# A change to a kernel

A Trainium2 kernel in Tile for eight cores. Each change is traced through the code before it is run; then its result is given, and at the end why.

## The inputs

From the reference program:

~~~python
D_MODEL = 2048
BATCH = 1
SEQ = 512
DEPTH = 2
CHUNK = 64
N_META = 16
D_A = D_MODEL // 2
CONV_WIDTH = 31
H_B = 8
DH_B = D_MODEL // (2 * H_B)
D_C = D_MODEL // 8
H_IDX = 16
D_IDX = 64
TOPK_MAX = 256
Q_BLOCK = 128
N_BUCKETS = 32
MAX_DISTANCE = 128
D_MIX_EVEN = D_A + H_B * DH_B
EVEN_SPLITS = (D_A, D_A, D_A, H_B * DH_B, D_C, H_B * DH_B, H_IDX * D_IDX, D_IDX, H_IDX)
P_EVEN = sum(EVEN_SPLITS)
H_C = 16
DK_C = D_MODEL // H_C
DV_C = D_MODEL // H_C
D_REC = H_C * DK_C
N_EVEN = (DEPTH + 1) // 2
N_ODD = DEPTH // 2
RMS_EPS = 1e-6
LN_EPS = 1e-5
NEG_INF = -1e30
kernel_name = 'chunk_causal_hybrid_conv_dsa_hgrn2'
_drawn_inputs = setup_float32
def setup_float32(seed: int = 0) -> dict:
    key = jax.random.key(0)
    ks = jax.random.split(key, 20)
    nrm = lambda k, shape, s: jax.random.normal(k, shape, jnp.float32) * s
    return {
        'x': nrm(ks[0], (BATCH, SEQ, D_MODEL), 1.0),
        'meta_tokens': nrm(ks[1], (N_META, D_MODEL), 1.0),
        'norm_gain': 1.0 + nrm(ks[2], (DEPTH, D_MODEL), 0.02),
        'final_norm_gain': 1.0 + nrm(ks[3], (D_MODEL,), 0.02),
        'rel_bias_table': nrm(ks[4], (N_BUCKETS, H_B), 0.5),
        'w_in_even': nrm(ks[5], (N_EVEN, D_MODEL, P_EVEN), D_MODEL ** -0.5),
        'conv_w': nrm(ks[6], (N_EVEN, CONV_WIDTH, D_A), CONV_WIDTH ** -0.5),
        'conv_b': nrm(ks[7], (N_EVEN, D_A), 0.01),
        'conv_ln_gain': 1.0 + nrm(ks[8], (N_EVEN, D_A), 0.02),
        'conv_ln_bias': nrm(ks[9], (N_EVEN, D_A), 0.01),
        'kv_norm_gain': 1.0 + nrm(ks[10], (N_EVEN, D_C), 0.02),
        'w_uk': nrm(ks[11], (N_EVEN, H_B, D_C, DH_B), D_C ** -0.5),
        'w_uv': nrm(ks[12], (N_EVEN, H_B, D_C, DH_B), D_C ** -0.5),
        'w_out_even': nrm(ks[13], (N_EVEN, D_MIX_EVEN, D_MODEL), D_MIX_EVEN ** -0.5),
        'w_in_odd': nrm(ks[14], (N_ODD, D_MODEL, 4 * D_REC), D_MODEL ** -0.5),
        'lb_logits': nrm(ks[15], (DEPTH, D_REC), 0.1),
        'rec_norm_gain': 1.0 + nrm(ks[16], (N_ODD, D_REC), 0.02),
        'w_out_odd': nrm(ks[17], (N_ODD, D_REC, D_MODEL), D_REC ** -0.5),
    }
def setup_float32(seed=0):
    import zlib
    import numpy as np
    out = dict(_drawn_inputs(seed))
    spreads = {}
    factors = {'norm_gain': 2.893,
     'final_norm_gain': 8.64,
     'conv_b': 8.0,
     'conv_ln_gain': 31.73,
     'conv_ln_bias': 58.231,
     'kv_norm_gain': 8.0,
     'lb_logits': 8.0,
     'rec_norm_gain': 25.773}
    for name, (base, spread) in spreads.items():
        noise = np.random.default_rng([zlib.crc32(name.encode()), seed]).standard_normal(out[name].shape)
        drawn = base * np.exp(spread * noise) if base else spread * noise
        out[name] = __import__('jax').numpy.asarray(drawn.astype(out[name].dtype))
    for name, factor in factors.items():
        out[name] = (out[name] * factor).astype(out[name].dtype)
    return out
def setup_inputs():
    return {k: jnp.asarray(v).astype(jnp.bfloat16) for k, v in setup_float32(0).items()}
~~~

## The kernel

This version passes the check below. Parts that the changes do not touch are left out, as marked.

~~~python
import math
import ml_dtypes
import numpy as np
import concourse.bass as bass
from concourse import mybir
BF = mybir.dt.bfloat16
F32 = mybir.dt.float32
ALU = mybir.AluOpType
ACT = mybir.ActivationFunctionType
AX = mybir.AxisListType
T = 528
D = 2048
NJ = 66
ALLAX = ("core_a", "core_b", "hbm")
NEG = -1.0e30
MARK = -3.0e38
VLEN = 656
HALF = ((0, 272), (272, 256))
def input_shard_spec():
    return {
        "conv_w": (None, None, ALLAX),
        "conv_b": (None, ALLAX),
# ... lines 23 to 31 left out
def _bucket(rel):
    nb, max_exact = 16, 8
    ret = np.where(rel > 0, nb, 0)
    n = np.abs(rel)
    nf = np.maximum(n, 1).astype(np.float32)
    large = max_exact + (
        np.log(nf / np.float32(max_exact)) / np.float32(math.log(128 / max_exact)) * np.float32(nb - max_exact)
    ).astype(np.int32)
    large = np.minimum(large, nb - 1)
    return ret + np.where(n < max_exact, n, large)
def _chunk(t):
    return np.where(t < 16, 0, 1 + (t - 16) // 64)
class _Consts:
    def __init__(self):
        self.cols = []
        self.at = {}
        self.n = 0
    def add(self, name, a):
        full = np.zeros((128, a.shape[1]), np.float32)
        full[: a.shape[0]] = a
        self.at[name] = (self.n, a.shape[0], a.shape[1])
        self.cols.append(full)
        self.n += a.shape[1]
    def array(self):
        return np.concatenate(self.cols, 1)
def _consts():
# ... lines 58 to 63 left out
    tq = 8 * np.arange(2, 66)
    tk = (np.arange(8)[:, None] + 8 * np.arange(66)[None, :]).reshape(-1)
    b.add("causal", (_chunk(tk)[None, :] > _chunk(tq)[:, None]).astype(np.float32))
    sel = np.zeros((64, 4, 8, 16), np.float32)
    for blk in range(4):
        for jj in range(16):
            sel[16 * blk + jj, blk, :, jj] = NEG
    b.add("sel", sel.reshape(64, 512))
    s = np.arange(128)[:, None]
    t = np.arange(128)[None, :]
    for L in (64, 32, 16):
# ... lines 75 to 80 left out
    for j in range(2, 66):
        sa[j, 0, j - 2] = 1
        sa[j, 1, 64 + j - 2] = 1
    f.add("selab", sa.reshape(66, 256))
    fold = np.zeros((128, 64), np.float32)
    fold[np.arange(64), np.arange(64)] = 1
    fold[64 + np.arange(64), np.arange(64)] = 1
    f.add("fold", fold)
    f.add("mhalf", np.full((128, 8), -0.5, np.float32))
    return b, f
def kernel(tc, ins, outs):
    nc = tc.nc
    G = [list(range(8))]
    pid = nc.partition_id()
    V, S, P, PE = nc.vector, nc.scalar, nc.gpsimd, nc.tensor
    dma = nc.sync.dma_start
    out = outs[0][0]
    cb, cf = _consts()
    cb_dram = nc.inline_tensor(cb.array().astype(ml_dtypes.bfloat16), name="cst_b")
    cf_dram = nc.inline_tensor(cf.array(), name="cst_f")
    vtab = nc.dram_tensor("vtab_own", [8, VLEN], BF)
    def dbg(name, ap, shape, dt):
        if not DBG:
            return
        d = nc.dram_tensor("dbg_" + name, shape, dt)
        dma(out=d[:], in_=ap)
    x = ins["x"][0]
    meta = ins["meta_tokens"]
    w1 = ins["w_in_even"][0]
    w1v = w1.rearrange("(k p) n -> p k n", p=128)
    wiv = ins["w_in_odd"][0].rearrange("(k p) n -> p k n", p=128)
    def gather(cc_pool_dst, src, pat):
        with tc.collective(replica_groups=G, shared_outs=[cc_pool_dst], sems=1) as cc:
            inc = cc.remote_dma_broadcast_einops(cc_pool_dst, src, remote_sem=cc.sems[0], repeat=pat)
            cc.wait_inc(cc.sems[0], inc, acquire=[cc_pool_dst])
    def a2a(dst, src):
        with tc.collective(replica_groups=G, shared_outs=[dst], sems=1) as cc:
            inc = cc.remote_dma_broadcast_einops(dst, src, remote_sem=cc.sems[0], rearrange="R p S f -> S p R f")
            cc.wait_inc(cc.sems[0], inc, acquire=[dst])
# ... lines 120 to 123 left out
    def A(name, shape, dt, off):
        return ar.tile(shape, dt, name=name, offset=off)
# ... lines 126 to 129 left out
    def wide():
        return psw.tile([128, 2, 512], F32, name="wide", tag="wide")
    def one():
        return pso.tile([128, 512], F32, name="one", tag="one")
    def oneb():
        return pso.tile([128, 1024], BF, name="oneb", tag="one")
    cbt = per_p.tile([128, cb.n], BF, name="cbt")
    cft = per_p.tile([128, cf.n], F32, name="cft")
    def B(name, rows=None, lo=0, hi=None):
        o, r, n = cb.at[name]
        return cbt[: (rows or r), o + lo : o + (n if hi is None else hi)]
    def F(name, rows=None, lo=0, hi=None):
        o, r, n = cf.at[name]
        return cft[: (rows or r), o + lo : o + (n if hi is None else hi)]
    pv = per_p.tile([128, 64], F32, name="pv")
    wout1 = per_p.tile([128, 16, 256], BF, name="wout1")
    win2 = [None] * 4
    h = per_p.tile([128, 2, T], F32, name="h")
    hg = [per_p.tile([128, 2, n], BF, name=f"hg{i}") for i, (_, n) in enumerate(HALF)]
    def rstd_cols(ss, n, scale, eps, pool, nm, eng=None):
        v = pool.tile([128, 8], F32, name=nm + "_v")
        r = pool.tile([128, 8], F32, name=nm + "_r")
        (eng or V).tensor_scalar(v[:, :n], ss, scale, eps, ALU.mult, ALU.add)
        P.tensor_tensor(r[:, :n], v[:, :n], F("mhalf", hi=n), ALU.pow)
        return r
    def diag_rows(o, r, rows, pool, nm):
        dg_ = pool.tile([128, 128], F32, name=f"{nm}_dg", bufs=2)
        V.tensor_scalar(dg_[:rows, :rows], F("id", rows, hi=rows), r, None, ALU.mult)
        PE.matmul(o, F("ones", rows), dg_[:rows, :rows], start=True, stop=True)
    with tc.sbuf_pool(name="l0", bufs=1) as l0:
        warm = l0.tile([1, 8], F32, name="warm")
        V.memset(warm[:], 0.0)
        S.activation(warm[:], warm[:], ACT.Silu)
        dma(out=cbt[:, 0:256], in_=cb_dram[:, 0:256])
        xo = A("xo", [66, D], BF, 16640)
        dma(out=xo[0:2], in_=meta.rearrange("(j r) d -> r j d", r=8)[bass.ds(pid, 1)].rearrange("a j d -> (a j) d"))
        dma(out=xo[2:66], in_=x.rearrange("(j r) d -> r j d", r=8)[bass.ds(pid, 1)].rearrange("a j d -> (a j) d"))
        prow = l0.tile([64, 128], BF, name="prow")
        NP = {}
        cur = [0]
        def prm(name, ap, rows):
            NP[name] = cur[0]
            nc.scalar.dma_start(out=prow[cur[0] : cur[0] + rows], in_=ap)
            cur[0] += rows
        g0 = ins["norm_gain"]
# ... lines 175 to 182 left out
        prm("gf", ins["final_norm_gain"].rearrange("(k p) -> k p", p=128), 2)
        NP["g1"] = cur[0]
        dma(
            out=prow[cur[0] : cur[0] + 2],
            in_=g0[1].rearrange("(r k p) -> r k p", r=8, p=128)[bass.ds(pid, 1)].rearrange("a k p -> (a k) p"),
        )
        cur[0] += 2
        npar = cur[0]
        def pc(name, i=0):
            return pv[:, NP[name] + i : NP[name] + i + 1]
        xt = []
        for n in range(4):
            t_ = A(f"xt{n}", [128, D], BF, 4096 * n)
            dma(out=t_[:], in_=x[128 * n : 128 * n + 128])
            xt.append(t_)
            if n == 0:
                dma(out=cft[:], in_=cf_dram[:])
                wkw = A("wkw", [128, 16, 80], BF, 29056)
                dma(out=wkw[:], in_=w1v[:, :, 6400:6480])
        mt = A("mt", [16, D], BF, 20864)
        dma(out=mt[:], in_=meta[:, :])
        wqi = A("wqi", [128, 16, 128], BF, 41856)
        dma(out=wqi[:], in_=w1v[:, :, bass.ds(pid * 128 + 5376, 128)])
        wm = A("wm", [128, 5, 16, 128], BF, 112256)
        def load_wm(si):
            base = (0, 1024, 3072, 4352, 2048)[si]
            dma(out=wm[:, si], in_=w1v[:, :, bass.ds(pid * 128 + base, 128)])
        load_wm(0)
        load_wm(1)
        tab = l0.tile([32, 8], BF, name="tab")
        dma(out=tab[:], in_=ins["rel_bias_table"][:, :])
        dma(out=cbt[:, 256:], in_=cb_dram[:, 256:])
        pp = oneb()
        PE.transpose(pp[:, :npar], prow[:npar], B("id", npar, hi=npar))
        V.tensor_copy(pv[:, :npar], pp[:, :npar])
        xoT = l0.tile([128, 16, 66], BF, name="xoT")
        for half in range(2):
            pt = oneb()
            for k in range(8):
                PE.transpose(pt[:, 66 * k : 66 * k + 66], xo[:, 128 * (8 * half + k) : 128 * (8 * half + k) + 128], B("id", 66, hi=66))
            V.tensor_copy(xoT[:, 8 * half : 8 * half + 8].rearrange("p a b -> p (a b)"), pt[:, :528])
        junk = A("junk", [128, D], BF, 24960)
        junkv = A("junkv", [128, D], BF, 54144)
        sso = l0.tile([128, 8], F32, name="sso")
        V.memset(sso[:], 1.0)
        S.activation(junk[:66], xo[:], ACT.Square, accum_out=sso[:66, 0:1])
        rso = rstd_cols(sso[:, 0:1], 1, 1.0 / D, 1e-6, l0, "rso")
        def hilo(src, n, nm, o1, o2):
            prod = A(nm + "_pr", [128, 16, n], F32, o1)
            hl = A(nm + "_hl", [128, 2, 16, n], BF, o2)
            gb = pv[:, NP["g0"] : NP["g0"] + 16].unsqueeze(2).to_broadcast([128, 16, n])
            for q in range(2):
                ks_ = slice(8 * q, 8 * q + 8)
                V.tensor_tensor(prod[:, ks_], src[:, ks_], gb[:, ks_], ALU.mult)
                S.copy(hl[:, 0, ks_], prod[:, ks_])
            for q in range(2):
                ks_ = slice(8 * q, 8 * q + 8)
                V.tensor_tensor(hl[:, 1, ks_], prod[:, ks_], hl[:, 0, ks_], ALU.subtract)
            return hl
        dg = A("cdiag", [128, 31, 128], BF, 96128)
        cwh = l0.tile([128, 31], F32, name="cwh")
        V.tensor_scalar(cwh[:], pv[:, NP["cw"] : NP["cw"] + 31], 0.5, None, ALU.mult)
        for i in range(14):
            P.tensor_scalar(dg[:, i], B("id"), cwh[:, i : i + 1], 1.0, ALU.mult, ALU.mult)
        xT = A("xT", [128, 16, T], BF, 62336)
        ss = l0.tile([128, 8], F32, name="ss")
        V.memset(ss[:], 1.0)
        def xtrans(n):
            rows, src = (128, xt[n]) if n < 4 else (16, mt)
            col = n + 1 if n < 4 else 0
            if n < 4:
                for half in range(2):
                    pt = oneb()
                    for k in range(8):
                        kk = 8 * half + k
                        PE.transpose(pt[:, 128 * k : 128 * k + 128], src[:, 128 * kk : 128 * kk + 128], B("id"))
                    dst = xT[:, 8 * half : 8 * half + 8, 16 + 128 * n : 144 + 128 * n]
                    srcv = pt[:].rearrange("p (a b) -> p a b", b=128)
                    if half == 0:
                        S.copy(dst, srcv)
                    else:
                        V.tensor_copy(dst, srcv)
            else:
                pt = oneb()
                for k in range(16):
                    PE.transpose(pt[:, 16 * k : 16 * k + 16], src[:, 128 * k : 128 * k + 128], B("id", 16, hi=16))
                V.tensor_copy(xT[:, :, 0:16], pt[:, :256].rearrange("p (a b) -> p a b", b=16))
            if n < 3 or n == 4:
                S.activation(junk[:rows], src[:rows], ACT.Square, accum_out=ss[:rows, col : col + 1])
            else:
                V.scalar_tensor_tensor(
                    junkv[:rows], src[:rows], 1.0, src[:rows], ALU.mult, ALU.mult, accum_out=ss[:rows, col : col + 1]
                )
        xtrans(0)
        wkw_hl = hilo(wkw, 80, "wkw", 31616, 36736)
        pk = one()
        for k in range(16):
            PE.matmul(pk[:66, :160], xoT[:, k], wkw_hl[:, :, k], start=(k == 0), stop=(k == 15))
        kw = l0.tile([66, 80], F32, name="kw")
        kw0 = l0.tile([66, 80], F32, name="kw0")
        kn = l0.tile([66, 64], F32, name="kn")
        khl = l0.tile([66, 2, 2, 64], BF, name="khl")
        kmine = l0.tile([128, 132], BF, name="kmine")
# ... lines 286 to 294 left out
        kall = l0.tile([128, 8, 132], BF, name="kall")
        gather(kall[:], kmine[:], "R p f -> S p R f")
        for n in range(1, 5):
            xtrans(n)
        pw = one()
        wv = kw[:, 64:80].rearrange("p (a b) -> p a b", b=2)
        wev = l0.tile([66, 2, 8], F32, name="wev")
# ... lines 302 to 304 left out
        wsg = l0.tile([128, 8], F32, name="wsg")
        wab = l0.tile([128, 8], F32, name="wab")
# ... lines 307 to 309 left out
        wqi_hl = hilo(wqi, 128, "wqi", 45952, 54144)
        pq = one()
        for hl in range(2):
            for k in range(16):
                PE.matmul(pq[:], wqi_hl[:, hl, k], xT[:, k, 16:T], start=(hl == 0 and k == 0), stop=(hl == 1 and k == 15))
        rs0 = rstd_cols(ss[:, 0:5], 5, 1.0 / D, 1e-6, l0, "rs0")
        rh0 = l0.tile([128, T], F32, name="rh0")
        pa, pb = one(), one()
        for n in range(5):
            rows = 16 if n == 0 else 128
            diag_rows(pb[:, :16] if n == 0 else pa[:, 128 * (n - 1) : 128 * n], rs0[:rows, n : n + 1], rows, l0, "rb0")
        S.copy(rh0[:, 0:16], pb[:, :16])
        S.copy(rh0[:, 16:T], pa[:])
        xn = A("xn", [128, 16, T], BF, 79232)
        def norm(k, eng):
            eng.scalar_tensor_tensor(xn[:, k], xT[:, k], pc("g0", k), rh0[:], ALU.mult, ALU.mult)
        for k in range(16):
            norm(k, V)
# ... lines 328 to 331 left out
        qrecv = A("qrecv", [128, 8, 128], BF, 2048)
# ... lines 333 to 335 left out
        for i in range(14, 31):
            V.tensor_scalar(dg[:, i], B("id"), cwh[:, i : i + 1], None, ALU.mult)
        S.copy(h[:], xT[:, bass.ds(pid * 2, 2)])
        P.memset(wm[:, 2, 0, 0:1], 0.0)
        load_wm(2)
        wc = A("wc", [128, 16, 256], BF, 104064)
        dma(out=wc[:], in_=w1v[:, :, 4096:4352])
        load_wm(3)
        load_wm(4)
        wuk = l0.tile([128, 2, 128], BF, name="wuk")
        dma(out=wuk[:], in_=ins["w_uk"][0][0].rearrange("(a p) d -> p a d", p=128))
        def project(si):
            o = wide()
            for half in range(2):
                for k in range(16):
                    PE.matmul(
                        o[:, half, :264], wm[:, si, k], xn[:, k, 264 * half : 264 * half + 264], start=(k == 0), stop=(k == 15)
                    )
            return o
        def v2(ap):
            return ap.rearrange("p (a b) -> p a b", a=2)
        ub = l0.tile([128, 30 + T], BF, name="ub")
        V.memset(ub[:, 0:30], 0.0)
        th = l0.tile([128, T], F32, name="th")
# ... lines 360 to 366 left out
        vt = l0.tile([8, VLEN], BF, name="vt")
        S.copy(vt[:, :512], pb0[:8, :512])
        S.copy(vt[:, 512:], pb1[:8, : VLEN - 512])
        dma(out=vtab[:, :], in_=vt[:])
# ... lines 371 to 374 left out
        acc = [A(f"acc{i}", [128, T], F32, 8192 + 2112 * i) for i in range(2)]
# ... lines 376 to 389 left out
        sc = wide()
        for half in range(2):
            PE.matmul(sc[:64, half, :264], F("fold"), acc[1][:, 264 * half : 264 * half + 264], start=True, stop=True)
        work = [A(f"work{i}", [64, T], F32, 16640 + 2112 * i) for i in range(2)]
        V.scalar_tensor_tensor(v2(work[0][:]), v2(B("causal")), NEG, sc[:64, :, :264], ALU.mult, ALU.add)
        dbg("work", work[0][:], [64, T], F32)
        m8 = l0.tile([64, 16, 8], F32, name="m8")
        def topk_rounds(lo, hi):
            for it in range(lo, hi):
                a, b_ = work[it % 2], work[(it + 1) % 2]
                V.max(out=m8[:, it], in_=a[:])
                V.match_replace(out=b_[:], in_to_replace=m8[:, it], in_values=a[:], imm_value=MARK)
        WB = [144 + 128 * b for b in range(4)]
        bst = [A(f"bst{b}", [128, WB[b] + 8], BF, 27200 + (0, 320, 896, 1728)[b]) for b in range(4)]
        bias = [l0.tile([128, WB[b]], BF, name=f"bias{b}") for b in range(4)]
        bstm = l0.tile([16, 24], BF, name="bstm")
        biasm = l0.tile([16, 16], BF, name="biasm")
        def vap(j0, nj, w):
            return bass.AP(vtab, 520 - 8 * j0, [[VLEN, 8], [-8, nj], [1, w]])
# ... lines 409 to 411 left out
        dma(out=bstm[:, :23], in_=vap(0, 2, 23))
        P.tensor_copy(biasm[:], bstm[:, bass.ds(7 - pid, 16)])
        wuv = l0.tile([128, 8, 2, 128], BF, name="wuv")
        for hh in range(8):
            dma(out=wuv[:, hh], in_=ins["w_uv"][0][hh].rearrange("(a p) d -> p a d", p=128))
        dma(out=wout1[:], in_=ins["w_out_even"][0].rearrange("(k p) n -> p k n", p=128))
        topk_rounds(0, 8)
        pcv = wide()
        for half in range(2):
            for i in range(31):
                PE.matmul(pcv[:, half, :264], dg[:, i], ub[:, i + 264 * half : i + 264 * half + 264], start=(i == 0), stop=(i == 30))
        uc = l0.tile([128, T], BF, name="uc")
        uq = l0.tile([128, T], BF, name="uq")
        S.activation(v2(uc[:]), pcv[:, :, :264], ACT.Identity, bias=pc("cb"))
        S.activation(uq[:], uc[:], ACT.Square)
        xon = l0.tile([128, 16, 66], BF, name="xon")
# ... lines 428 to 431 left out
        craw = l0.tile([66, 256], F32, name="craw")
        ssc = l0.tile([128, 8], F32, name="ssc")
        junk2 = l0.tile([66, 256], BF, name="junk2")
# ... lines 435 to 438 left out
        cn = l0.tile([66, 256], BF, name="cn")
        S.activation(cn[:], craw[:], ACT.Copy, scale=rsc[:66, 0:1])
        pst = one()
        stt = l0.tile([128, 10], F32, name="stt")
# ... lines 443 to 452 left out
        cmine = l0.tile([128, 132], BF, name="cmine")
# ... lines 454 to 457 left out
        call = l0.tile([128, 8, 132], BF, name="call")
        gather(call[:], cmine[:], "R p f -> S p R f")
        sta = l0.tile([128, 8, 10], F32, name="sta")
        gather(sta[:], stt[:], "R p f -> S p R f")
        qT = l0.tile([128, T], BF, name="qT")
# ... lines 463 to 468 left out
        wukT = l0.tile([128, 256], BF, name="wukT")
        S.activation(wukT[:], puk[:, :256], ACT.Copy, scale=128 ** -0.5)
        def to_send(dst, ps, fn):
            for half in range(2):
                S.activation(
                    dst[:, :, 33 * half : 33 * half + 33], ps[:, half, :264].rearrange("p (j r) -> p r j", r=8), fn
                )
# ... lines 476 to 485 left out
        ga = l0.tile([128, T], BF, name="ga")
        S.activation(v2(ga[:]), project(4)[:, :, :264], ACT.Silu)
        cT = l0.tile([128, 2, T], BF, name="cT")
# ... lines 489 to 491 left out
        cs = l0.tile([128, 5, 256], BF, name="cs")
# ... lines 493 to 498 left out
        topk_rounds(8, 16)
        nm = l0.tile([64, T], BF, name="nm")
        V.scalar_tensor_tensor(
            nm[:].rearrange("p (j r) -> p j r", r=8),
            work[0][:].rearrange("p (r j) -> p j r", r=8),
            -2.0e38,
            B("causal").rearrange("p (r j) -> p j r", r=8),
            ALU.is_gt,
            ALU.max,
        )
        dbg("nm", nm[:], [64, T], BF)
        sts = l0.tile([128, 10], F32, name="sts")
        V.tensor_reduce(sts[:], sta[:].rearrange("p r n -> p n r"), AX.X, ALU.add)
        V.tensor_scalar(sts[:], sts[:], 1.0 / 1024, None, ALU.mult)
        mu2 = l0.tile([128, 5], F32, name="mu2")
# ... lines 514 to 517 left out
        mr = l0.tile([128, 5], F32, name="mr")
# ... lines 519 to 525 left out
        lnx = l0.tile([128, T], F32, name="lnx")
        for t0, n_, bank in ((16, 512, 0), (0, 16, 1)):
# ... lines 528 to 530 left out
        lns = l0.tile([128, T], BF, name="lns")
        S.activation(lns[:], lnx[:], ACT.Silu, scale=pc("lng"), bias=pc("lnb"))
        amine = l0.tile([128, T], BF, name="amine")
# ... lines 534 to 537 left out
        for si, off in ((1, 62336), (0, 70528), (2, 41856), (3, 50048)):
# ... lines 539 to 543 left out
        dma(out=wout2[:], in_=ins["w_out_odd"][0].rearrange("(k p) n -> p k n", p=128))
# ... lines 545 to 553 left out
        for b in (-1, 0, 1, 2, 3):
# ... lines 555 to 560 left out
            for i, (s0, w) in enumerate(pieces):
# ... lines 562 to 565 left out
                if b >= 0:
                    PE.matmul(o, B("sel", lo=128 * b, hi=128 * b + 128), nm[:, s0 : s0 + w], start=False, stop=True)
            np_ = len(pieces)
            lv = wd[:rows, :np_, : pieces[0][1]]
            mx = l0.tile([128, 1], F32, name="mx", bufs=2)
            V.tensor_reduce(mx[:rows], lv, AX.XY, ALU.max, negate=True)
            pr = l0.tile([128, T], BF, name="pr", bufs=2)
            sm = l0.tile([128, 1], F32, name="sm", bufs=2)
# ... lines 574 to 576 left out
            rr = l0.tile([128, 1], F32, name="rr", bufs=2)
# ... lines 578 to 584 left out
            pT = l0.tile([128, 5, 128], BF, name="pT", bufs=2)
# ... lines 586 to 609 left out
        bmine = l0.tile([128, 8, 66], BF, name="bmine")
# ... lines 611 to 621 left out
        hsum = l0.tile([128, 2, T], BF, name="hsum")
        hall = [A(f"hall{i}", [128, 8, 2, n], BF, 112256 + 8704 * i) for i, (_, n) in enumerate(HALF)]
        TB = [[(0, 16), (16, 128), (144, 128)], [(272, 128), (400, 128)]]
        hss = [None, None]
        def y_half(i):
# ... lines 627 to 642 left out
            st = l0.tile([128, 3], F32, name=f"hst{i}")
# ... lines 644 to 653 left out
            sa_ = l0.tile([128, 8, 3], F32, name=f"hsa{i}")
            gather(sa_[:], st[:], "R p f -> S p R f")
            hss[i] = sa_
        def norm_half(i):
            t0, n = HALF[i]
            sr = l0.tile([128, 3], F32, name=f"hsr{i}")
            V.tensor_reduce(sr[:], hss[i][:].rearrange("p r n -> p n r"), AX.X, ALU.add)
            rs1 = rstd_cols(sr[:], 3, 1.0 / D, 1e-6, l0, f"rs1{i}")
            pr_ = one()
            for q, (c0, w) in enumerate(TB[i]):
                diag_rows(pr_[:, c0 - t0 : c0 - t0 + w], rs1[:w, q : q + 1], w, l0, "rh1")
            for a in range(2):
                V.scalar_tensor_tensor(hg[i][:, a], h[:, a, t0 : t0 + n], pc("g1", a), pr_[:, :n], ALU.mult, ALU.mult)
            gather(hall[i][:].rearrange("p r a b -> p r (a b)"), hg[i][:].rearrange("p a b -> p (a b)"), "R p f -> S p R f")
# ... lines 668 to 672 left out
    with tc.sbuf_pool(name="l1", bufs=1) as l1:
        lbd = l1.tile([128, 2], F32, name="lbd")
        V.tensor_tensor(lbd[:], pv[:, NP["lb"] : NP["lb"] + 2], pv[:, NP["lb"] + 2 : NP["lb"] + 4], ALU.subtract)
        lbt = l1.tile([128, 2], F32, name="lbt")
        S.activation(lbt[:], lbd[:], ACT.Tanh, scale=0.5)
        fsc = l1.tile([128, 2], F32, name="fsc")
        fbi = l1.tile([128, 2], F32, name="fbi")
        fmn = l1.tile([128, 2], F32, name="fmn")
# ... lines 681 to 684 left out
        eps = l1.tile([128, 1], F32, name="eps")
# ... lines 686 to 692 left out
        osend = [l1.tile([128, 2, 256], BF, name=f"osend{i}") for i in range(2)]
        oall = [A(f"oall{i}", [128, 8, 512], BF, 8192 * i) for i in range(2)]
        h2 = A("h2", [128, 2, 512], F32, 16640)
        sq2 = l1.tile([128, 2, 512], BF, name="sq2")
        ffs = [None, None]
        def w1t(nm, n=256, dt=F32, bufs=2, tag=None):
            if tag:
                return l1.tile([128, 2, n], dt, name=nm, tag=tag, bufs=4)
            return l1.tile([128, 2, n], dt, name=nm, bufs=bufs)
        def seg(i, si):
            t0, n = HALF[i]
            o = wide()
            for hd in range(2):
                for k in range(16):
                    PE.matmul(
                        o[:, hd, :n], win2[si][:, k, 128 * hd : 128 * hd + 128], hall[i][:, k // 2, k % 2], start=(k == 0), stop=(k == 15)
                    )
            return o[:, :, :n]
        def seg_f(i):
            t0, n = HALF[i]
            sl = slice(t0, t0 + n)
            tf = l1.tile([128, 2, 272], F32, name="tf", bufs=2)
            S.activation(tf[:, :, :n], seg(i, 1), ACT.Tanh, scale=0.5)
            ff = l1.tile([128, 2, 272], F32, name="ff", bufs=2)
            for hd in range(2):
                V.tensor_scalar(ff[:, hd, :n], tf[:, hd, :n], fsc[:, hd : hd + 1], fbi[:, hd : hd + 1], ALU.mult, ALU.add)
            V.tensor_scalar(kk_[:, :, sl], ff[:, :, :n], -1.0, 1.0, ALU.mult, ALU.add)
            ffs[i] = ff
        def seg_q(i):
            t0, n = HALF[i]
            S.activation(qq[:, :, t0 : t0 + n], seg(i, 0), ACT.Silu)
        def seg_g(i):
            t0, n = HALF[i]
            S.activation(gg[:, :, t0 : t0 + n], seg(i, 3), ACT.Silu)
        def seg_v(i):
            t0, n = HALF[i]
            for c in ((0, 1, 2) if i == 0 else (3, 4)):
                rows, c0 = (16, 0) if c == 0 else (128, 16 + 128 * (c - 1) - t0)
                pvv = one()
                for k in range(16):
                    PE.matmul(
                        pvv[:rows, :256], hall[i][:, k // 2, k % 2, c0 : c0 + rows], win2[2][:, k], start=(k == 0), stop=(k == 15)
                    )
                S.copy(vv[:rows, c], pvv[:rows, :256])
        lev = [None, None]
        car = [None, None]
        def prep(i):
# ... lines 740 to 742 left out
            E_ = P if i == 0 else V
            lf = l1.tile([128, 2, 272], F32, name="lf", bufs=2)
# ... lines 745 to 761 left out
            nb = l1.tile([128, 2, 2], F32, name="nb", bufs=2)
            dec = l1.tile([128, 2, 2], F32, name="dec", bufs=2)
# ... lines 764 to 815 left out
            if i == 0:
                km = l1.tile([128, 2, 16], BF, name="km")
                em = l1.tile([128, 2, 16], BF, name="em")
# ... lines 819 to 824 left out
        def states(i):
            lv_, qin, kst, dec = lev[i]
            chunks = [(1, 0), (2, 1)] if i == 0 else [(3, 0), (4, 1)]
            if i == 0:
# ... lines 829 to 832 left out
                kms = l1.tile([16, 256], BF, name="kms")
# ... lines 834 to 843 left out
                st_ = l1.tile([128, 256], F32, name="state", bufs=3)
# ... lines 845 to 855 left out
            for c, ci in chunks:
                s_b = l1.tile([128, 256], BF, name="s_b", bufs=3)
# ... lines 858 to 862 left out
                new = l1.tile([128, 256], F32, name="state", bufs=3)
# ... lines 864 to 869 left out
        def outputs(i, sb, chunks):
# ... lines 871 to 874 left out
            for hd in range(2):
                hs_ = slice(128 * hd, 128 * hd + 128)
                att = []
                for nm_, kt, qt in lv_:
# ... lines 879 to 882 left out
                    am = l1.tile([128, 256], BF, name=f"am_{nm_}", bufs=2)
# ... lines 884 to 897 left out
                o2 = l1.tile([128, 256], BF, name="o2", bufs=2)
# ... lines 899 to 901 left out
                lr = l1.tile([128, 256], F32, name="lr", bufs=2)
# ... lines 903 to 907 left out
        def o_gather(i):
            gather(oall[i][:], osend[i][:].rearrange("p a b -> p (a b)"), "R p f -> S p R f")
        outv = out.rearrange("(n p) (r c) -> n p r c", p=128, r=8)
        fst = [None, None]
        def y2(i):
# ... lines 913 to 928 left out
            st4 = l1.tile([128, 2], F32, name=f"st4{i}")
            S.copy(st4[:], pst4[:, :2])
            st4a = l1.tile([128, 8, 2], F32, name=f"st4a{i}")
            gather(st4a[:], st4[:], "R p f -> S p R f")
            fst[i] = st4a
        def final(i):
            st4s = l1.tile([128, 2], F32, name=f"st4s{i}")
            V.tensor_reduce(st4s[:], fst[i][:].rearrange("p r n -> p n r"), AX.X, ALU.add)
            rsf = rstd_cols(st4s[:], 2, 1.0 / D, 1e-6, l1, f"rsf{i}")
            fin = l1.tile([128, 2, 256], BF, name=f"fin{i}")
# ... lines 939 to 972 left out
DBG = False
~~~

## The check

Each version is built for the chip and then run in the instruction-level simulator with its race detector on. The run must end, and the outputs must be finite and agree with the reference within bounds. A version can fail by a data race, a semaphore race, a deadlock, NaN or inf, wrong values, a read of memory that it has not written, or a refusal by the build. The simulator fills memory that was never written with NaN and refuses most reads of bytes that still belong to an earlier tile. Tile gives a tile its slot at its first write; tiles of one tag take their slots in the order in which the code first writes them, while other ready work may be reordered; a deadlock over slots is found when the kernel is built.

## Change 1, to the kernel above

~~~diff
--- before.py
+++ after.py
@@ -63,12 +63,13 @@
     b.add("onehot", oh)
     tq = 8 * np.arange(2, 66)
     tk = (np.arange(8)[:, None] + 8 * np.arange(66)[None, :]).reshape(-1)
-    b.add("causal", (_chunk(tk)[None, :] > _chunk(tq)[:, None]).astype(np.float32))
+    caus = (_chunk(tk)[None, :] > _chunk(tq)[:, None]).astype(np.float32)
+    b.add("causal", np.concatenate([caus[:, :264], caus[:, 264:]], 0))
     sel = np.zeros((64, 4, 8, 16), np.float32)
     for blk in range(4):
         for jj in range(16):
             sel[16 * blk + jj, blk, :, jj] = NEG
-    b.add("sel", sel.reshape(64, 512))
+    b.add("sel", np.tile(sel.reshape(64, 512), (2, 1)))
     s = np.arange(128)[:, None]
     t = np.arange(128)[None, :]
     for L in (64, 32, 16):
@@ -82,10 +83,13 @@
         sa[j, 0, j - 2] = 1
         sa[j, 1, 64 + j - 2] = 1
     f.add("selab", sa.reshape(66, 256))
-    fold = np.zeros((128, 64), np.float32)
-    fold[np.arange(64), np.arange(64)] = 1
-    fold[64 + np.arange(64), np.arange(64)] = 1
-    f.add("fold", fold)
+    a64 = np.arange(64)
+    fold = np.zeros((128, 2, 128), np.float32)
+    for hf in range(2):
+        fold[a64, hf, 64 * hf + a64] = 1
+        fold[64 + a64, hf, 64 * hf + a64] = 1
+    f.add("fold", fold.reshape(128, 256))
+    f.add("swap", np.roll(np.eye(128, dtype=np.float32), 64, axis=0))
     f.add("mhalf", np.full((128, 8), -0.5, np.float32))
     return b, f
 def kernel(tc, ins, outs):
@@ -161,9 +165,6 @@
         V.memset(warm[:], 0.0)
         S.activation(warm[:], warm[:], ACT.Silu)
         dma(out=cbt[:, 0:256], in_=cb_dram[:, 0:256])
-        xo = A("xo", [66, D], BF, 16640)
-        dma(out=xo[0:2], in_=meta.rearrange("(j r) d -> r j d", r=8)[bass.ds(pid, 1)].rearrange("a j d -> (a j) d"))
-        dma(out=xo[2:66], in_=x.rearrange("(j r) d -> r j d", r=8)[bass.ds(pid, 1)].rearrange("a j d -> (a j) d"))
         prow = l0.tile([64, 128], BF, name="prow")
         NP = {}
         cur = [0]
@@ -182,68 +183,39 @@
         prm("rg", ins["rec_norm_gain"][0].rearrange("(k p) -> k p", p=128), 2)
         prm("gf", ins["final_norm_gain"].rearrange("(k p) -> k p", p=128), 2)
         NP["g1"] = cur[0]
-        dma(
-            out=prow[cur[0] : cur[0] + 2],
-            in_=g0[1].rearrange("(r k p) -> r k p", r=8, p=128)[bass.ds(pid, 1)].rearrange("a k p -> (a k) p"),
-        )
         cur[0] += 2
         npar = cur[0]
         def pc(name, i=0):
             return pv[:, NP[name] + i : NP[name] + i + 1]
-        xt = []
+        dma(
+            out=prow[NP["g1"] : NP["g1"] + 2],
+            in_=g0[1].rearrange("(r k p) -> r k p", r=8, p=128)[bass.ds(pid, 1)].rearrange("a k p -> (a k) p"),
+        )
+        xt = [A(f"xt{n}", [128, D], BF, 4096 * n) for n in range(4)]
+        mt = A("mt", [16, D], BF, 20864)
+        wqi = A("wqi", [128, 16, 128], BF, 41856)
+        wkw = A("wkw", [128, 16, 80], BF, 29056)
         for n in range(4):
-            t_ = A(f"xt{n}", [128, D], BF, 4096 * n)
-            dma(out=t_[:], in_=x[128 * n : 128 * n + 128])
-            xt.append(t_)
-            if n == 0:
-                dma(out=cft[:], in_=cf_dram[:])
-                wkw = A("wkw", [128, 16, 80], BF, 29056)
-                dma(out=wkw[:], in_=w1v[:, :, 6400:6480])
-        mt = A("mt", [16, D], BF, 20864)
+            dma(out=xt[n][:], in_=x[128 * n : 128 * n + 128])
+            if n == 1:
+                dma(out=wqi[:], in_=w1v[:, :, bass.ds(pid * 128 + 5376, 128)])
         dma(out=mt[:], in_=meta[:, :])
-        wqi = A("wqi", [128, 16, 128], BF, 41856)
-        dma(out=wqi[:], in_=w1v[:, :, bass.ds(pid * 128 + 5376, 128)])
+        dma(out=cft[:], in_=cf_dram[:])
+        xo = A("xo", [66, D], BF, 16640)
+        dma(out=xo[0:2], in_=meta.rearrange("(j r) d -> r j d", r=8)[bass.ds(pid, 1)].rearrange("a j d -> (a j) d"))
+        dma(out=xo[2:66], in_=x.rearrange("(j r) d -> r j d", r=8)[bass.ds(pid, 1)].rearrange("a j d -> (a j) d"))
+        dma(out=wkw[:], in_=w1v[:, :, 6400:6480])
         wm = A("wm", [128, 5, 16, 128], BF, 112256)
         def load_wm(si):
             base = (0, 1024, 3072, 4352, 2048)[si]
             dma(out=wm[:, si], in_=w1v[:, :, bass.ds(pid * 128 + base, 128)])
         load_wm(0)
         load_wm(1)
-        tab = l0.tile([32, 8], BF, name="tab")
-        dma(out=tab[:], in_=ins["rel_bias_table"][:, :])
-        dma(out=cbt[:, 256:], in_=cb_dram[:, 256:])
         pp = oneb()
         PE.transpose(pp[:, :npar], prow[:npar], B("id", npar, hi=npar))
         V.tensor_copy(pv[:, :npar], pp[:, :npar])
-        xoT = l0.tile([128, 16, 66], BF, name="xoT")
-        for half in range(2):
-            pt = oneb()
-            for k in range(8):
-                PE.transpose(pt[:, 66 * k : 66 * k + 66], xo[:, 128 * (8 * half + k) : 128 * (8 * half + k) + 128], B("id", 66, hi=66))
-            V.tensor_copy(xoT[:, 8 * half : 8 * half + 8].rearrange("p a b -> p (a b)"), pt[:, :528])
         junk = A("junk", [128, D], BF, 24960)
         junkv = A("junkv", [128, D], BF, 54144)
-        sso = l0.tile([128, 8], F32, name="sso")
-        V.memset(sso[:], 1.0)
-        S.activation(junk[:66], xo[:], ACT.Square, accum_out=sso[:66, 0:1])
-        rso = rstd_cols(sso[:, 0:1], 1, 1.0 / D, 1e-6, l0, "rso")
-        def hilo(src, n, nm, o1, o2):
-            prod = A(nm + "_pr", [128, 16, n], F32, o1)
-            hl = A(nm + "_hl", [128, 2, 16, n], BF, o2)
-            gb = pv[:, NP["g0"] : NP["g0"] + 16].unsqueeze(2).to_broadcast([128, 16, n])
-            for q in range(2):
-                ks_ = slice(8 * q, 8 * q + 8)
-                V.tensor_tensor(prod[:, ks_], src[:, ks_], gb[:, ks_], ALU.mult)
-                S.copy(hl[:, 0, ks_], prod[:, ks_])
-            for q in range(2):
-                ks_ = slice(8 * q, 8 * q + 8)
-                V.tensor_tensor(hl[:, 1, ks_], prod[:, ks_], hl[:, 0, ks_], ALU.subtract)
-            return hl
-        dg = A("cdiag", [128, 31, 128], BF, 96128)
-        cwh = l0.tile([128, 31], F32, name="cwh")
-        V.tensor_scalar(cwh[:], pv[:, NP["cw"] : NP["cw"] + 31], 0.5, None, ALU.mult)
-        for i in range(14):
-            P.tensor_scalar(dg[:, i], B("id"), cwh[:, i : i + 1], 1.0, ALU.mult, ALU.mult)
         xT = A("xT", [128, 16, T], BF, 62336)
         ss = l0.tile([128, 8], F32, name="ss")
         V.memset(ss[:], 1.0)
@@ -267,13 +239,52 @@
                 for k in range(16):
                     PE.transpose(pt[:, 16 * k : 16 * k + 16], src[:, 128 * k : 128 * k + 128], B("id", 16, hi=16))
                 V.tensor_copy(xT[:, :, 0:16], pt[:, :256].rearrange("p (a b) -> p a b", b=16))
-            if n < 3 or n == 4:
+            if n in (0, 2, 4):
                 S.activation(junk[:rows], src[:rows], ACT.Square, accum_out=ss[:rows, col : col + 1])
             else:
                 V.scalar_tensor_tensor(
                     junkv[:rows], src[:rows], 1.0, src[:rows], ALU.mult, ALU.mult, accum_out=ss[:rows, col : col + 1]
                 )
-        xtrans(0)
+        def hilo(src, n, nm, o1, o2):
+            prod = A(nm + "_pr", [128, 16, n], F32, o1)
+            hl = A(nm + "_hl", [128, 2, 16, n], BF, o2)
+            gb = pv[:, NP["g0"] : NP["g0"] + 16].unsqueeze(2).to_broadcast([128, 16, n])
+            for q in range(2):
+                ks_ = slice(8 * q, 8 * q + 8)
+                V.tensor_tensor(prod[:, ks_], src[:, ks_], gb[:, ks_], ALU.mult)
+                S.copy(hl[:, 0, ks_], prod[:, ks_])
+            for q in range(2):
+                ks_ = slice(8 * q, 8 * q + 8)
+                V.tensor_tensor(hl[:, 1, ks_], prod[:, ks_], hl[:, 0, ks_], ALU.subtract)
+            return hl
+        for n in range(5):
+            xtrans(n)
+        rs0 = rstd_cols(ss[:, 0:5], 5, 1.0 / D, 1e-6, l0, "rs0")
+        rh0 = l0.tile([128, T], F32, name="rh0")
+        pa, pb = one(), one()
+        for n in range(5):
+            rows = 16 if n == 0 else 128
+            diag_rows(pb[:, :16] if n == 0 else pa[:, 128 * (n - 1) : 128 * n], rs0[:rows, n : n + 1], rows, l0, "rb0")
+        S.copy(rh0[:, 0:16], pb[:, :16])
+        S.copy(rh0[:, 16:T], pa[:])
+        xn = A("xn", [128, 16, T], BF, 79232)
+        def norm(k, eng):
+            eng.scalar_tensor_tensor(xn[:, k], xT[:, k], pc("g0", k), rh0[:], ALU.mult, ALU.mult)
+        wqi_hl = hilo(wqi, 128, "wqi", 45952, 54144)
+        pq = one()
+        for hl in range(2):
+            for k in range(16):
+                PE.matmul(pq[:], wqi_hl[:, hl, k], xT[:, k, 16:T], start=(hl == 0 and k == 0), stop=(hl == 1 and k == 15))
+        xoT = l0.tile([128, 16, 66], BF, name="xoT")
+        for half in range(2):
+            pt = oneb()
+            for k in range(8):
+                PE.transpose(pt[:, 66 * k : 66 * k + 66], xo[:, 128 * (8 * half + k) : 128 * (8 * half + k) + 128], B("id", 66, hi=66))
+            V.tensor_copy(xoT[:, 8 * half : 8 * half + 8].rearrange("p a b -> p (a b)"), pt[:, :528])
+        sso = l0.tile([128, 8], F32, name="sso")
+        V.memset(sso[:], 1.0)
+        S.activation(junk[:66], xo[:], ACT.Square, accum_out=sso[:66, 0:1])
+        rso = rstd_cols(sso[:, 0:1], 1, 1.0 / D, 1e-6, l0, "rso")
         wkw_hl = hilo(wkw, 80, "wkw", 31616, 36736)
         pk = one()
         for k in range(16):
@@ -294,8 +305,6 @@
         V.tensor_copy(kmine[:], pkt[:, :132])
         kall = l0.tile([128, 8, 132], BF, name="kall")
         gather(kall[:], kmine[:], "R p f -> S p R f")
-        for n in range(1, 5):
-            xtrans(n)
         pw = one()
         wv = kw[:, 64:80].rearrange("p (a b) -> p a b", b=2)
         wev = l0.tile([66, 2, 8], F32, name="wev")
@@ -307,24 +316,18 @@
         V.tensor_scalar(wsg[:], pw[:, :8], 0.0, 2.0, ALU.is_ge, ALU.mult)
         V.tensor_scalar(wsg[:], wsg[:], -1.0, None, ALU.add)
         V.tensor_tensor(wab[:], pw[:, :8], wsg[:], ALU.mult)
-        wqi_hl = hilo(wqi, 128, "wqi", 45952, 54144)
-        pq = one()
-        for hl in range(2):
-            for k in range(16):
-                PE.matmul(pq[:], wqi_hl[:, hl, k], xT[:, k, 16:T], start=(hl == 0 and k == 0), stop=(hl == 1 and k == 15))
-        rs0 = rstd_cols(ss[:, 0:5], 5, 1.0 / D, 1e-6, l0, "rs0")
-        rh0 = l0.tile([128, T], F32, name="rh0")
-        pa, pb = one(), one()
-        for n in range(5):
-            rows = 16 if n == 0 else 128
-            diag_rows(pb[:, :16] if n == 0 else pa[:, 128 * (n - 1) : 128 * n], rs0[:rows, n : n + 1], rows, l0, "rb0")
-        S.copy(rh0[:, 0:16], pb[:, :16])
-        S.copy(rh0[:, 16:T], pa[:])
-        xn = A("xn", [128, 16, T], BF, 79232)
-        def norm(k, eng):
-            eng.scalar_tensor_tensor(xn[:, k], xT[:, k], pc("g0", k), rh0[:], ALU.mult, ALU.mult)
+        dg = A("cdiag", [128, 31, 128], BF, 96128)
+        cwh = l0.tile([128, 31], F32, name="cwh")
+        V.tensor_scalar(cwh[:], pv[:, NP["cw"] : NP["cw"] + 31], 0.5, None, ALU.mult)
+        for i in range(14):
+            P.tensor_scalar(dg[:, i], B("id"), cwh[:, i : i + 1], 1.0, ALU.mult, ALU.mult)
         for k in range(16):
-            norm(k, V)
+            if k < 12:
+                norm(k, V)
+            else:
+                xr = l0.tile([128, T], F32, name="xr", tag="tf32", bufs=2)
+                P.tensor_tensor(xr[:], xT[:, k], rh0[:], ALU.mult)
+                S.activation(xn[:, k], xr[:], ACT.Copy, scale=pc("g0", k))
         qsend = A("qsend", [128, 8, 2, 64], BF, 0)
         pqv = pq[:].rearrange("p (j r) -> p r j", r=8)
         S.copy(qsend[:, :, 0], pqv)
@@ -336,8 +339,11 @@
         for i in range(14, 31):
             V.tensor_scalar(dg[:, i], B("id"), cwh[:, i : i + 1], None, ALU.mult)
         S.copy(h[:], xT[:, bass.ds(pid * 2, 2)])
-        P.memset(wm[:, 2, 0, 0:1], 0.0)
+        S.copy(wm[:, 2, 0, 0:1], qrecv[:, 0, 0:1])
+        tab = l0.tile([32, 8], BF, name="tab")
         load_wm(2)
+        dma(out=tab[:], in_=ins["rel_bias_table"][:, :])
+        dma(out=cbt[:, 256:], in_=cb_dram[:, 256:])
         wc = A("wc", [128, 16, 256], BF, 104064)
         dma(out=wc[:], in_=w1v[:, :, 4096:4352])
         load_wm(3)
@@ -356,7 +362,7 @@
             return ap.rearrange("p (a b) -> p a b", a=2)
         ub = l0.tile([128, 30 + T], BF, name="ub")
         V.memset(ub[:, 0:30], 0.0)
-        th = l0.tile([128, T], F32, name="th")
+        th = l0.tile([128, T], F32, name="th", tag="tf32", bufs=2)
         pgv = project(0)
         pgg = project(1)
         S.activation(v2(th[:]), pgg[:, :, :264], ACT.Tanh, scale=0.5)
@@ -387,18 +393,26 @@
                 V.tensor_scalar(acc[0][:], rl[:], wsg[:, 0:1], None, ALU.mult)
             else:
                 V.scalar_tensor_tensor(acc[p % 2][:], rl[:], wsg[:, p : p + 1], acc[(p + 1) % 2][:], ALU.mult, ALU.add)
-        sc = wide()
+        sc = one()
         for half in range(2):
-            PE.matmul(sc[:64, half, :264], F("fold"), acc[1][:, 264 * half : 264 * half + 264], start=True, stop=True)
-        work = [A(f"work{i}", [64, T], F32, 16640 + 2112 * i) for i in range(2)]
-        V.scalar_tensor_tensor(v2(work[0][:]), v2(B("causal")), NEG, sc[:64, :, :264], ALU.mult, ALU.add)
-        dbg("work", work[0][:], [64, T], F32)
-        m8 = l0.tile([64, 16, 8], F32, name="m8")
+            PE.matmul(
+                sc[:, :264],
+                F("fold", lo=128 * half, hi=128 * half + 128),
+                acc[1][:, 264 * half : 264 * half + 264],
+                start=(half == 0),
+                stop=(half == 1),
+            )
+        score = A("score", [128, 264], F32, 16640)
+        work = [A(f"work{i}", [128, 264], F32, 17696 + 1056 * i) for i in range(2)]
+        V.scalar_tensor_tensor(score[:], B("causal"), NEG, sc[:, :264], ALU.mult, ALU.add)
+        m8 = l0.tile([128, 128], F32, name="m8")
         def topk_rounds(lo, hi):
             for it in range(lo, hi):
-                a, b_ = work[it % 2], work[(it + 1) % 2]
-                V.max(out=m8[:, it], in_=a[:])
-                V.match_replace(out=b_[:], in_to_replace=m8[:, it], in_values=a[:], imm_value=MARK)
+                a = work[it % 2] if it else score
+                b_ = work[(it + 1) % 2]
+                V.max(out=m8[:, 8 * it : 8 * it + 8], in_=a[:])
+                if it < 15:
+                    V.match_replace(out=b_[:], in_to_replace=m8[:, 8 * it : 8 * it + 8], in_values=a[:], imm_value=MARK)
         WB = [144 + 128 * b for b in range(4)]
         bst = [A(f"bst{b}", [128, WB[b] + 8], BF, 27200 + (0, 320, 896, 1728)[b]) for b in range(4)]
         bias = [l0.tile([128, WB[b]], BF, name=f"bias{b}") for b in range(4)]
@@ -415,7 +429,6 @@
         for hh in range(8):
             dma(out=wuv[:, hh], in_=ins["w_uv"][0][hh].rearrange("(a p) d -> p a d", p=128))
         dma(out=wout1[:], in_=ins["w_out_even"][0].rearrange("(k p) n -> p k n", p=128))
-        topk_rounds(0, 8)
         pcv = wide()
         for half in range(2):
             for i in range(31):
@@ -496,17 +509,6 @@
             for a in range(2):
                 PE.transpose(pt[:rows, 128 * a : 128 * a + 128], cT[:, a, 128 * n : 128 * n + rows], B("id"))
             S.copy(cs[:rows, n], pt[:rows, :256])
-        topk_rounds(8, 16)
-        nm = l0.tile([64, T], BF, name="nm")
-        V.scalar_tensor_tensor(
-            nm[:].rearrange("p (j r) -> p j r", r=8),
-            work[0][:].rearrange("p (r j) -> p j r", r=8),
-            -2.0e38,
-            B("causal").rearrange("p (r j) -> p j r", r=8),
-            ALU.is_gt,
-            ALU.max,
-        )
-        dbg("nm", nm[:], [64, T], BF)
         sts = l0.tile([128, 10], F32, name="sts")
         V.tensor_reduce(sts[:], sta[:].rearrange("p r n -> p n r"), AX.X, ALU.add)
         V.tensor_scalar(sts[:], sts[:], 1.0 / 1024, None, ALU.mult)
@@ -523,7 +525,7 @@
             bank = 1 if n == 0 else 0
             diag_rows(pr2[:, bank, o0 : o0 + rows], rln[:rows, n : n + 1], rows, l0, "rl0")
             diag_rows(pm2[:, bank, o0 : o0 + rows], mr[:rows, n : n + 1], rows, l0, "rm0")
-        lnx = l0.tile([128, T], F32, name="lnx")
+        lnx = l0.tile([128, T], F32, name="lnx", tag="tf32", bufs=2)
         for t0, n_, bank in ((16, 512, 0), (0, 16, 1)):
             tsl = slice(t0, t0 + n_)
             V.tensor_tensor(lnx[:, tsl], uc[:, tsl], pr2[:, bank, :n_], ALU.mult)
@@ -535,6 +537,17 @@
         aall = A("aall", [128, 8, T], BF, 79232)
         gather(aall[:], amine[:], "R p f -> S p R f")
         dbg("amine", amine[:], [128, T], BF)
+        topk_rounds(0, 16)
+        sw = one()
+        PE.matmul(sw[:, :128], F("swap"), m8[:], start=True, stop=True)
+        thr = l0.tile([128, 1], F32, name="thr")
+        cand = l0.tile([128, 128], F32, name="cand")
+        V.tensor_tensor(cand[:, 0:127], m8[:, 0:127], sw[:, 126::-1], ALU.min)
+        V.tensor_tensor(cand[:, 127:128], m8[:, 127:128], sw[:, 127:128], ALU.max)
+        V.tensor_reduce(thr[:], cand[:], AX.X, ALU.max)
+        nm = l0.tile([128, 264], BF, name="nm")
+        V.scalar_tensor_tensor(nm[:], score[:], thr[:], B("causal"), ALU.is_lt, ALU.max)
+        dbg("nm", nm[:], [128, 264], BF)
         for si, off in ((1, 62336), (0, 70528), (2, 41856), (3, 50048)):
             win2[si] = A(f"win2{si}", [128, 16, 256], BF, off)
             if si == 2:
@@ -563,8 +576,15 @@
                 for a in range(2):
                     PE.matmul(o, qpk[:, a, b if b >= 0 else 4, :rows], cT[:, a, s0 : s0 + w], start=(a == 0), stop=False)
                 PE.matmul(o, B("id", rows, hi=rows), bs[:rows, s0 : s0 + w], start=False, stop=(b < 0))
-                if b >= 0:
-                    PE.matmul(o, B("sel", lo=128 * b, hi=128 * b + 128), nm[:, s0 : s0 + w], start=False, stop=True)
+                for hf in range(2) if b >= 0 else ():
+                    hp_ = slice(64 * hf, 64 * hf + 64)
+                    PE.matmul(
+                        o.rearrange("p (j r) -> p j r", r=8)[:, :, 4 * hf : 4 * hf + 4],
+                        cbt[hp_, cb.at["sel"][0] + 128 * b : cb.at["sel"][0] + 128 * b + 128],
+                        nm[hp_].rearrange("p (r j) -> p j r", r=4)[:, s0 // 8 : (s0 + w) // 8],
+                        start=False,
+                        stop=(hf == 1),
+                    )
             np_ = len(pieces)
             lv = wd[:rows, :np_, : pieces[0][1]]
             mx = l0.tile([128, 1], F32, name="mx", bufs=2)
~~~

### Trace

1. Hunks in order.
- Consts: "causal" goes [64,528] to [128,264]; "sel" goes to 128 rows; "fold" goes 64 to 256 columns; "swap" is new, 128 F32 columns.
- Load order: `xo`, `cft`, `wkw`, `wqi`, the g1 rows of `prow`, `tab` and `cbt[:, 256:]` move later. All five `xtrans` run first, and squares 1 and 3 go to VectorE.
- `rs0`/`rh0`, `wqi_hl` and `pq` move ahead of `xoT`, `rso` and `wkw_hl`; `cdiag` moves later.
- Norms 12 to 15 become a GpSimd multiply into `xr` (tag "tf32", bufs 2) and a ScalarE scaled copy. `th` and `lnx` join that tag.
- `P.memset(wm...)` becomes `S.copy(wm[:, 2, 0, 0:1], qrecv[:, 0, 0:1])`.
- `sc` becomes one bank; `score` and `work` are [128,264] at 16640, 17696 and 18752; `m8` is [128,128].
- The 16 rounds move behind the `aall` gather; `sw`, `cand`, `thr` and a [128,264] `nm` follow.
- The attention loop's single `sel` matmul becomes two, on partitions 0-63 and 64-127.

2. Consts. `tk` has index r*66+j, so columns 0-263 hold r=0..3 and 264-527 hold r=4..7. Rows 0-63 of the new "causal" are the first half and rows 64-127 the second. `np.tile` repeats "sel" for both row halves. "swap" is an identity rolled by 64 rows, which is symmetric.

3. Are constants or parameters read before their moved loads? `cft` loads before `diag_rows` and `F("mhalf")` use it. The g1 rows are loaded before `PE.transpose(pp[:, :npar], prow[:npar], ...)`. Up to the late load of `cbt[:, 256:]`, the printed reads are all `B("id")`, which the unchanged program also takes from the early part. The positions of "id" and "onehot" are in left-out lines of `_consts`, and no printed line reads "causal" or "sel" early. `tab` is loaded after its new `tile` call; its use is in left-out lines after that.

4. Arena. `xo` occupies 16640-20736 and `mt` starts at 20864. `junkv` (54144-58240) overlaps `wqi_hl` (54144-62336). The last `junkv` write, in `xtrans(3)`, precedes the first `wqi_hl` write in the code, and nothing reads `junkv` later. `wkw_pr` ends at 36736, `wkw_hl` at 41856, and `wqi` starts there. `score` ends at 17696, `work[0]` at 18752 and `work[1]` at 19808, all over `xo`, whose last readers (the transposes and the square) come earlier. The longer life of `score` meets no printed tile: `aall` is at 79232 and `bst` at 27200. `h2` at 16640 belongs to the later pool.

5. Can PSUM slots lock? `pq` now lives across two `pt`, `pk`, `pkt` and `pw`. Its readers, the `qsend` copies, need `pq` and the bytes of `xt0`. Those are freed after `xtrans(0)`, and nothing in the printed lines makes them depend on `pk` or `pw`. No cycle shows. For "tf32", each `xr` ends at its activation, `th` ends in the left-out gate lines, and `lnx` comes last, so two slots can rotate.

6. The new norms. `P.tensor_tensor(xr[:], xT[:, k], rh0[:], ALU.mult)` has only SBUF operands, as GpSimd requires. k=12..15 write `xn[:, 12]` to `xn[:, 15]`, and k=0..11 stay on VectorE. Only the rounding order differs. `ACT.Copy` with a [P,1] scale is a legal pointer operand.

7. Does `S.copy(wm[:, 2, 0, 0:1], qrecv[...])` race with `load_wm(2)`? Both are tracked accesses to `wm`, so the load waits on the copy. The read of `qrecv` should follow its exchange; that call is in left-out lines. The byte is then overwritten by the load.

8. `sc`. half=0 uses fold columns 0-127, whose nonzero outputs are rows 0-63; half=1 uses columns 128-255, with outputs 64-127. Both write all of `sc[:, :264]`, start on the first and stop on the second, with K=128. That is 1056 bytes of one bank. The sums are right, since the other half adds zeros.

9. The rounds. it=0 reads `score`, writes `m8[:, 0:8]` and `work[1]`. it=1 reads `work[1]`, writes `work[0]`. it=7 reads `work[1]`, writes `work[0]`. it=14 reads `work[0]`, writes `work[1]`. it=15 reads `work[1]` and fills `m8[:, 120:128]`. All of `m8` is written before the swap matmul.

10. The threshold. For two descending lists a and b, the 128th of the union is the maximum of a127, b127 and min(a_i, b_(126-i)) for i=0..126. `sw[:, 126::-1]` supplies b126..b0, 127 elements against `m8[:, 0:127]`; the last column takes the maximum. The formula is right. One PSUM input per VectorE instruction is legal, and a step of -1 is an ordinary step; how the builder takes the slice is not shown. For a query with 80 allowed keys the threshold is about -1e30, and `ALU.max` with "causal" masks the rest. The old program also removed 16*8=128, so the count agrees. Polarity: `is_lt` gives 1 for a key to be masked, as before.

11. Space. `cft` grows 1280 bytes, `cand` and `thr` add about 544, `cbt` loses 528 and `nm` 528, so growth is under 1 KiB. The total cannot be formed from the printed lines.

12. The mask matmuls. In block 0, hf=0 has lhsT `cbt[0:64, ...]`, [64,128], and rhs `nm[0:64]` as [64, w/8, 4]. It writes columns 8j+0..3 of `o`. hf=1 has partitions 64-127 for both operands and writes columns 8j+4..7. Token 8j+4*hf+r matches column r*66+j of half hf, so the indices are right for block 0 and, by `s0 // 8`, for the later pieces. Both take K=64 and start at 0 or 64, which are legal starts.

13. Are those two writes ordered? By the Trainium skill's tensor engine page, the row position follows where lhsT and rhs start in SBUF. hf=0 therefore uses rows 0-63 of the array and hf=1 rows 64-127: two different row tiles of one tiling mode. Both write all 128 partitions of the same `o`, one piece within one bank. The columns are disjoint, but the skill's PSUM page says that different row tiles may not access one bank at the same time, that software must synchronise them, and that such writes raise `PSUM_COLLISION`. It reports the error at 4 or more fp32 columns per matmul; here each writes w/2, for example 72 columns when w=144.

14. Does anything printed separate them? They are adjacent in the innermost `for hf` loop, on the same queue, with no reader between, so no semaphore arises. Tile leaves two TensorE instructions in queue order, and queue order does not keep row tiles apart. In-order completion does not close this, since differently placed tiles run concurrently. The old form had one matmul at rows 0-63 between K=128 matmuls, so no such pair existed there. It recurs for every piece of blocks 0 to 3.

15. Weighing. Dataflow, selection arithmetic, arena and slots hold in the printed lines. The negative-step slice is a small build risk, and an exact score tie at the threshold a smaller value risk. The strongest fault is the pair of `sel` matmuls from row tiles 0 and 64 into one PSUM bank with nothing between them, present on every schedule that keeps them adjacent. The forecast is a bank conflict reported as a data race.

Verdict before the run: it fails with a data race (chance of passing: 27 in 100).

### Result

The version failed with a data race.

~~~text
concourse.bass_interp.WorkerRaceCondition: Worker process crashed during simulation: 1 (exit code 1), 2 (exit code 1), 3 (exit code 1), 4 (exit code 1), 5 (exit code 1), 6 (exit code 1), 7 (exit code 1), 8 (exit code 1)
Worker 1 raised bass_rust.PsumBankConflict: PSUM bank conflict (core 0): PE WRITE(wide_1124) and the earlier PE WRITE(wide_1124) both use PSUM bank 0, partitions 0-31, and nothing orders them: the earlier instruction is PE instruction #960 and engine PE is only synchronized with PE instructions through #946. PSUM collision: two Tensor Engine matmuls from different row tiles (stationary operands at SBUF partitions 0 and 64, tiling mode 64x128) write the same PSUM bank quadrant (partitions 0-127 and 0-127) without ordering. The PE array runs different row tiles of one tiling mode concurrently; o [cut]
Prior Instruction I-1128 :  PE Matmult out=[dt.float32@wide_1124_set:[[1024, 128], [8, 18], [1, 4]]] in=[dt.bfloat16@nm_1078_set:[[264, 64], [1, 18], [66, 4]], dt.bfloat16@cbt_113_set+1176:[[2200, 64], [1, 128]]] start_tensor_calc=False stop_tensor_calc=False tile_size=(64, 128) tile_position=(0, 0) ldweights=False  layer=timed_kernel
Current Instruction I-1129 :  PE Matmult out=[dt.float32@wide_1124_set+4:[[1024, 128], [8, 18], [1, 4]]] in=[dt.bfloat16@nm_1078_set+16896:[[264, 64], [1, 18], [66, 4]], dt.bfloat16@cbt_113_set+141976:[[2200, 64], [1, 128]]] start_tensor_calc=False stop_tensor_calc=True tile_size=(64, 128) tile_position=(64, 0) ldweights=False  update:S[PE_88]+=4 layer=timed_kernel
Prior Instruction Traceback:
File "kernel.py", line 581, in kernel
PE.matmul(
~~~

## Trying a fix

Steps 12 to 14 found it. Instructions I-1128 and I-1129 are the `hf=0` and `hf=1` `sel` matmuls: K=64, tile positions (0, 0) and (64, 0), outputs in `wide_1124` at +0 and +4, both in bank 0. PE instruction #960 is the earlier one, and PE is synchronized only through #946. The message is cut after "concurrently; o".

~~~diff
--- before.py
+++ after.py
@@ -542,11 +542,21 @@
         PE.matmul(sw[:, :128], F("swap"), m8[:], start=True, stop=True)
         thr = l0.tile([128, 1], F32, name="thr")
-        cand = l0.tile([128, 128], F32, name="cand")
+        cand = A("cand", [128, 128], F32, 17696)
         V.tensor_tensor(cand[:, 0:127], m8[:, 0:127], sw[:, 126::-1], ALU.min)
         V.tensor_tensor(cand[:, 127:128], m8[:, 127:128], sw[:, 127:128], ALU.max)
         V.tensor_reduce(thr[:], cand[:], AX.X, ALU.max)
-        nm = l0.tile([128, 264], BF, name="nm")
-        V.scalar_tensor_tensor(nm[:], score[:], thr[:], B("causal"), ALU.is_lt, ALU.max)
-        dbg("nm", nm[:], [128, 264], BF)
+        nm = l0.tile([128, T], BF, name="nm")
+        V.memset(nm[:], 0.0)
+        for hf in range(2):
+            hp_ = slice(64 * hf, 64 * hf + 64)
+            V.scalar_tensor_tensor(
+                nm[hp_, :].rearrange("p (j r) -> p j r", r=8)[:, :, 4 * hf : 4 * hf + 4],
+                score[hp_, :].rearrange("p (r j) -> p j r", r=4),
+                thr[hp_, :],
+                B("causal")[hp_, :].rearrange("p (r j) -> p j r", r=4),
+                ALU.is_lt,
+                ALU.max,
+            )
+        dbg("nm", nm[:], [128, T], BF)
         for si, off in ((1, 62336), (0, 70528), (2, 41856), (3, 50048)):
             win2[si] = A(f"win2{si}", [128, 16, 256], BF, off)
@@ -577,13 +587,6 @@
                     PE.matmul(o, qpk[:, a, b if b >= 0 else 4, :rows], cT[:, a, s0 : s0 + w], start=(a == 0), stop=False)
                 PE.matmul(o, B("id", rows, hi=rows), bs[:rows, s0 : s0 + w], start=False, stop=(b < 0))
-                for hf in range(2) if b >= 0 else ():
-                    hp_ = slice(64 * hf, 64 * hf + 64)
-                    PE.matmul(
-                        o.rearrange("p (j r) -> p j r", r=8)[:, :, 4 * hf : 4 * hf + 4],
-                        cbt[hp_, cb.at["sel"][0] + 128 * b : cb.at["sel"][0] + 128 * b + 128],
-                        nm[hp_].rearrange("p (r j) -> p j r", r=4)[:, s0 // 8 : (s0 + w) // 8],
-                        start=False,
-                        stop=(hf == 1),
-                    )
+                if b >= 0:
+                    PE.matmul(o, B("sel", lo=128 * b, hi=128 * b + 128), nm[:, s0 : s0 + w], start=False, stop=True)
             np_ = len(pieces)
             lv = wd[:rows, :np_, : pieces[0][1]]
~~~

One K=128 matmul per piece leaves no pair of row tiles. Rows 0-63 of `nm` carry r=0..3, rows 64-127 carry r=4..7, and the zeros elsewhere add nothing, so the mask is the same. `nm` grows 528 bytes, while `cand` gives back 512 by taking the dead bytes of `work[0]`. What remains is a tight pool, a refused view, or wrong values in the new selection or in left-out lines, which the early stop hid. Chance of passing: 84 in 100.

The patched version passed the check.

The run confirms that the patched version passes; it was not run on a chip. The patch cures the fault: each piece of blocks 0 to 3 has one `sel` matmul on 128 rows, so no row-tile pair is left. It gives up the half-width `nm` and adds a memset of it. No run tested the move of `cand` to 17696 alone, so that hunk is not proven needed.

## Why change 1 failed

The deciding rule is on the Trainium skill's PSUM page and in the message: different row tiles of one tiling mode may not write one bank quadrant unordered, and neither disjoint columns nor queue order helps.

A chip would be harmed: the PSUM page measured error 1004 at four or more fp32 columns per matmul.

The trace in hindsight. The forecast was right. Step 13 decided it, and step 14 correctly refused to let queue order or in-order completion close it.

Three statements in step 1 are false. Its list of loads that move later includes `wqi`, but that load moves earlier, from behind `mt` to right behind `xt[1]`. It also includes the g1 rows of `prow`, but that load still follows `prm("gf", ...)` and still precedes the load of `xt[0]`; it moves only past Python lines that issue nothing. The third is "squares 1 and 3 go to VectorE". The old test `if n < 3 or n == 4` already sent n=3 to VectorE, so only square 1 moved.

Step 4 is wrong that `h2` belongs to the later pool. `A("h2", [128, 2, 512], F32, 16640)` places it by offset in the arena `ar`, over the bytes of `score`. That is harmless: `h2` is written later in the program, and Tile makes its first write wait for the last use of the tiles written earlier on those bytes.

The failing version's build ended and its run reached the attention loop, which settles step 15's doubt about the negative-step slice. The patched version keeps the new threshold, and its outputs agreed with the reference within the bounds, so a score tie did no visible harm on these inputs. Steps 3 and 7 rested partly on left-out lines: the place of "id" and the exchange that fills `qrecv`.

To carry over. When a matmul is split into halves of the contraction partitions, check the start partition of each stationary operand: TensorE writes from different row tiles of one tiling mode must not reach the same PSUM bank and quadrant unordered, whether or not they accumulate and even in disjoint columns.
